# Two-layer hybrid transformer block with convolution, memory attention, windowed attention and experts

A Trainium2 kernel in Tile, and a series of changes to it. Each change is traced through the code, then its result is given.

The first phase normalises `h`, runs a gated 31-tap convolution and memory attention, projects out, runs a gated feed-forward in 11 blocks of 256 columns, and then runs windowed attention with a second projection. The second phase routes 256 tokens to eight experts, gathers up to 128 tokens per expert with one-hot matmuls, and scatters the results back into `h`; a `tc.If` block handles counts above 128. Most projections are three float32r matmuls over high and low halves, accumulated in PSUM and evacuated by ScalarE and VectorE. Weights stream from the sync queue through eight `raw` slots and three slots each of `whi` and `wlo`. Generated semaphores order the engines, and nested `ExitStack` scopes decide which SBUF pools occupy space at the same time.

## The inputs

The reference program's inputs, by name, type and shape:

~~~text
x: float32 [1, 256, 1024]
mem: float32 [1, 256, 1024]
mem_norm_g: float32 [1024]
w_mem_kv: float32 [1024, 512]
mem_k_norm_g: float32 [64]
cv_attn_norm_g: float32 [1, 1024]
cv_w_in: float32 [1, 1024, 1792]
cv_b_glu: float32 [1, 1536]
cv_dw_w: float32 [1, 31, 768]
cv_dw_b: float32 [1, 768]
cv_ln_g: float32 [1, 768]
cv_ln_b: float32 [1, 768]
cv_memq_norm_g: float32 [1, 64]
cv_w_out: float32 [1, 1024, 1024]
cv_ffn_norm_g: float32 [1, 1024]
cv_w_gate: float32 [1, 1024, 2816]
cv_w_up: float32 [1, 1024, 2816]
cv_w_down: float32 [1, 2816, 1024]
sw_attn_norm_g: float32 [1, 1024]
sw_w_in: float32 [1, 1024, 1536]
sw_q_norm_g: float32 [1, 64]
sw_k_norm_g: float32 [1, 64]
sw_sinks: float32 [1, 12]
sw_memq_norm_g: float32 [1, 64]
sw_w_out: float32 [1, 1024, 1024]
sw_ffn_norm_g: float32 [1, 1024]
sw_router: float32 [1, 1024, 8]
sw_we_gate: float32 [1, 8, 1024, 3584]
sw_we_up: float32 [1, 8, 1024, 3584]
sw_we_down: float32 [1, 8, 3584, 1024]
~~~

## The kernel

This version passes the check below.

~~~python
from contextlib import ExitStack
import concourse.bass as bass
import concourse.tile as tile
from concourse import mybir
from concourse._compat import with_exitstack
F32 = mybir.dt.float32
F32R = mybir.dt.float32r
BF16 = mybir.dt.bfloat16
I32 = mybir.dt.int32
U32 = mybir.dt.uint32
AF = mybir.ActivationFunctionType
OP = mybir.AluOpType
AX = mybir.AxisListType
PSUM = bass.MemoryType.PSUM
P = 128
S = 256
D = 1024
KD = D // P
CH = 768
NCT = CH // P
CW = 31
HD = 64
FF = 2816
NE = 8
FE = 3584
FC = 512
QH = 12
KVH = 4
RMS_EPS = 1e-6
LN_EPS = 1e-5
BIG = 1e30
@with_exitstack
def hybrid_kernel(
    ctx: ExitStack, tc: tile.TileContext,
    x, mem, mem_norm_g, w_mem_kv, mem_k_norm_g, cv_attn_norm_g, cv_w_in, cv_b_glu, cv_dw_w, cv_dw_b,
    cv_ln_g, cv_ln_b, cv_memq_norm_g, cv_w_out, cv_ffn_norm_g, cv_w_gate, cv_w_up, cv_w_down,
    sw_attn_norm_g, sw_w_in, sw_q_norm_g, sw_k_norm_g, sw_sinks, sw_memq_norm_g, sw_w_out,
    sw_ffn_norm_g, sw_router, sw_we_gate, sw_we_up, sw_we_down, out,
):
    nc = tc.nc
    act, dve, pool, pe, sp = nc.scalar, nc.vector, nc.gpsimd, nc.tensor, nc.sync
    consts = ctx.enter_context(tc.tile_pool(name="consts", bufs=1))
    raw = ctx.enter_context(tc.tile_pool(name="raw", bufs=8))
    split = ctx.enter_context(tc.tile_pool(name="split", bufs=3))
    sm = ctx.enter_context(tc.tile_pool(name="sm", bufs=4))
    def load_rows(src, nk):
        t = raw.tile([P, 2048], F32, name="raw", tag="raw")
        v = t.rearrange("p (k n) -> p k n", k=nk)
        sp.dma_start(v, src.rearrange("(k p) n -> p k n", p=P))
        return v
    def halves(v, low=None):
        k, n = v.shape[1], v.shape[2]
        hi = split.tile([P, 2048], F32R, name="whi", tag="whi").rearrange("p (k n) -> p k n", k=k)
        lo = split.tile([P, 2048], F32R, name="wlo", tag="wlo").rearrange("p (k n) -> p k n", k=k)
        act.copy(hi, v)
        (low or dve).tensor_tensor(lo, v, hi.bitcast(F32), op=OP.subtract)
        return hi, lo
    def mm3(ps, a, b, first, last):
        ah, al = a
        bh, bl = b
        pe.matmul(ps, ah, bh, start=first, stop=False)
        pe.matmul(ps, al, bh, start=False, stop=False)
        pe.matmul(ps, ah, bl, start=False, stop=last)
    h = consts.tile([P, 2, D], F32, name="h")
    for t in range(2):
        sp.dma_start(h[:, t, :], x[0, t * P:(t + 1) * P, :])
    rows = consts.tile([P, P], F32, name="rows")
    pool.memset(rows, 0.0)
    offs = {}
    r0 = 0
    for name, src, n in (("cvg", cv_attn_norm_g, D), ("bglu", cv_b_glu, 2 * CH), ("dwb", cv_dw_b, CH),
                         ("memg", mem_norm_g, D), ("lng", cv_ln_g, CH), ("lnb", cv_ln_b, CH),
                         ("ffg", cv_ffn_norm_g, D), ("swg", sw_attn_norm_g, D), ("sfg", sw_ffn_norm_g, D)):
        flat = src if len(src.shape) == 1 else src[0]
        act.dma_start(rows[r0:r0 + n // P, :], flat.rearrange("(r c) -> r c", c=P))
        offs[name] = r0
        r0 += n // P
    for name, src in (("hmk", mem_k_norm_g), ("hmq0", cv_memq_norm_g), ("hsq", sw_q_norm_g),
                      ("hsk", sw_k_norm_g), ("hmq1", sw_memq_norm_g)):
        flat = src if len(src.shape) == 1 else src[0]
        two = bass.AP(tensor=flat.tensor, offset=flat.offset, ap=[[0, 2], [1, HD]])
        pool.dma_start(rows[r0:r0 + 1, :].rearrange("p (a d) -> p a d", a=2), two[None])
        offs[name] = r0
        r0 += 1
    sinks = consts.tile([P, QH], F32, name="sinks")
    pool.dma_start(sinks, bass.AP(tensor=sw_sinks.tensor, offset=sw_sinks.offset, ap=[[0, P], [1, QH]]))
    router = consts.tile([P, KD, NE], F32, name="router")
    pool.dma_start(router, sw_router[0].rearrange("(k p) e -> p k e", p=P))
    ident = consts.tile([P, P], F32, name="ident")
    pool.memset(ident, 0.0)
    pool.affine_select(ident, ident, pattern=[[-1, P]], compare_op=OP.not_equal, fill=1.0, base=0,
                       channel_multiplier=1)
    ones = consts.tile([P, P], F32, name="ones")
    pool.memset(ones, 1.0)
    neghalf = consts.tile([P, 16], F32, name="neghalf")
    pool.memset(neghalf, -0.5)
    iota = consts.tile([P, P], F32, name="iota")
    pool.iota(iota, pattern=[[1, P]], base=0, channel_multiplier=0, allow_small_or_imprecise_dtypes=True)
    tri = consts.tile([P, P], F32, name="tri")
    pool.memset(tri, 1.0)
    pool.affine_select(tri, tri, pattern=[[1, P]], compare_op=OP.is_ge, fill=0.0, base=-1,
                       channel_multiplier=-1)
    dist = consts.tile([P, S], F32, name="dist")
    pool.iota(dist, pattern=[[-1, S]], base=P, channel_multiplier=1, allow_small_or_imprecise_dtypes=True)
    pool.affine_select(dist, dist, pattern=[[-1, S]], compare_op=OP.is_ge, fill=BIG, base=P,
                       channel_multiplier=1)
    pool.affine_select(dist, dist, pattern=[[1, S]], compare_op=OP.is_ge, fill=BIG, base=-1,
                       channel_multiplier=-1)
    cols = consts.tile([P, P], F32, name="cols")
    dww = consts.tile([P, NCT, 32], F32, name="dww")
    def col(name, k=0):
        return cols[:, offs[name] + k:offs[name] + k + 1]
    def finish():
        for t in range(2):
            sp.dma_start(out[0, t * P:(t + 1) * P, :], h[:, t, :])
    def powneghalf(ss, n, inv, eps):
        ms = sm.tile([P, 16], F32, name="ms", tag="ms")
        r = sm.tile([P, 16], F32, name="rs", tag="rs")
        pool.tensor_scalar(ms[:, :n], ss, inv, eps, op0=OP.mult, op1=OP.add)
        pool.tensor_tensor(r[:, :n], ms[:, :n], neghalf[:, :n], op=OP.pow)
        return r
    with ExitStack() as ph:
        big = ph.enter_context(tc.tile_pool(name="big", bufs=1))
        xp = ph.enter_context(tc.tile_pool(name="xp", bufs=2))
        wk = ph.enter_context(tc.tile_pool(name="wk", bufs=2))
        pacc = ph.enter_context(tc.tile_pool(name="pacc", bufs=4, space=PSUM))
        pmm = ph.enter_context(tc.tile_pool(name="pmm", bufs=2, space=PSUM))
        ptp = ph.enter_context(tc.tile_pool(name="ptp", bufs=2, space=PSUM))
        def acc_bank(name):
            return pacc.tile([P, 512], F32, name=name, tag="acc")
        def mm_bank(name):
            return pmm.tile([P, 512], F32, name=name, tag="mm")
        def tp_bank(name):
            return ptp.tile([P, 512], F32, name=name, tag="tp")
        l0 = ExitStack()
        big0 = l0.enter_context(tc.tile_pool(name="big0", bufs=1))
        wk0 = l0.enter_context(tc.tile_pool(name="wk0", bufs=2))
        dwt = raw.tile([P, 2048], F32, name="raw", tag="raw")[:, :CH]
        act.dma_start(dwt[:CW, :], cv_dw_w[0])
        pc = tp_bank("pc")
        pe.transpose(pc[:, :r0], rows[:r0, :], ident[:r0, :r0])
        dve.tensor_copy(cols[:, :r0], pc[:, :r0])
        for name in ("hmq0", "hsq", "hmq1"):
            dve.tensor_scalar_mul(col(name), col(name), 0.125)
        pw = tp_bank("pw")
        for c in range(NCT):
            pe.transpose(pw[:, c * 32:c * 32 + CW], dwt[:CW, c * P:(c + 1) * P], ident[:CW, :CW])
        dve.tensor_copy(dww[:, :, :CW],
                        pw[:, :NCT * 32].rearrange("p (c w) -> p c w", c=NCT)[:, :, :CW])
        def scaled(src, dst):
            ss = sm.tile([P, 2], F32, name="ss", tag="ss")
            xn = dst or big.tile([P, 2, D], F32, name="xn", tag="xn")
            junk = [wk.tile([P, D], BF16, name="junk", tag="hsq") for _ in range(2)]
            act.activation(junk[0], src[:, 0, :], AF.Square, accum_out=ss[:, 0:1])
            dve.tensor_tensor_reduce(junk[1], src[:, 1, :], src[:, 1, :], 1.0, 0.0, op0=OP.mult, op1=OP.add,
                                     accum_out=ss[:, 1:2])
            r = powneghalf(ss, 2, 1.0 / D, RMS_EPS)
            for t in range(2):
                dve.tensor_scalar_mul(xn[:, t, :], src[:, t, :], r[:, t:t + 1])
            return xn
        def pair_tile(name):
            hi = xp.tile([P, KD, S], F32R, name=name + "h", tag="xh")
            lo = xp.tile([P, KD, S], F32R, name=name + "l", tag="xl")
            return hi, lo
        def normed_T(src, g, dst=None):
            xn = scaled(src, dst)
            hi, lo = pair_tile("x")
            for kk in range(KD // 2):
                b = tp_bank("xt").rearrange("p (a n) -> p a n", a=2)
                for a in range(2):
                    for t in range(2):
                        pe.transpose(b[:, a, t * P:(t + 1) * P], xn[:, t, (2 * kk + a) * P:(2 * kk + a + 1) * P],
                                     ident)
                for a in range(2):
                    k = 2 * kk + a
                    act.activation(hi[:, k, :], b[:, a, :], AF.Identity, scale=col(g, k))
                    dve.scalar_tensor_tensor(lo[:, k, :], b[:, a, :], col(g, k), hi[:, k, :].bitcast(F32),
                                             op0=OP.mult, op1=OP.subtract)
            return hi, lo
        def head_norm(ps3, nh, dst3):
            sq = wk.tile([P, 512], F32, name="hsq", tag="hsq").rearrange("p (n d) -> p n d", d=HD)[:, :nh, :]
            act.activation(sq, ps3, AF.Square)
            ss = sm.tile([P, 16], F32, name="hss", tag="hss")
            dve.reduce_sum(ss[:, :nh], sq, axis=AX.X)
            r = powneghalf(ss[:, :nh], nh, 1.0 / HD, RMS_EPS)
            return r
        def norm_heads(ps3, nh, dsts):
            r = head_norm(ps3, nh, None)
            for n0, cnt, dst in dsts:
                dve.tensor_tensor(dst, ps3[:, n0:n0 + cnt, :],
                                  r[:, n0:n0 + cnt, None].to_broadcast([P, cnt, HD]), op=OP.mult)
        def heads_T(src, npair, g, dst, t):
            b = tp_bank("ht")
            for q in range(npair):
                pe.transpose(b[:, q * P:(q + 1) * P], src[:, q * P:(q + 1) * P], ident)
            act.activation(dst[:, 0:npair, t * P:(t + 1) * P],
                           b[:, :npair * P].rearrange("p (q n) -> p q n", q=npair), AF.Identity, scale=col(g))
        big1 = None
        def attend(qT, kT, v, nt, dst, slopes=None, sink=None):
            nk = nt * P
            sc = [acc_bank(f"sc{par}") for par in range(2)]
            for par in range(2):
                pe.matmul(sc[par][:, :nk], qT(par), kT(par), start=True, stop=True)
            ne = nk
            nm = sm.tile([P, 2], F32, name="nm", tag="nm")
            if slopes is not None:
                s = big1.tile([P, 2, S + 1], F32, name="s", tag="s", bufs=2)
                ne = nk + 1
                pool.tensor_copy(s[:, :, nk:nk + 1], sink[:, :, None])
                for par in range(2):
                    dve.scalar_tensor_tensor(s[:, par, :nk], dist[:, S - nk:], -slopes[par], sc[par][:, :nk],
                                             op0=OP.mult, op1=OP.add)
                sc = [s[:, 0, :], s[:, 1, :]]
                dve.tensor_reduce(nm, s[:, :, :ne], axis=AX.X, op=OP.max, negate=True)
            else:
                for par in range(2):
                    dve.tensor_reduce(nm[:, par:par + 1], sc[par][:, :ne], axis=AX.X, op=OP.max, negate=True)
            den = sm.tile([P, 2], F32, name="den", tag="den")
            pr = wk.tile([P, 2, S + 1], F32, name="pr", tag="pr")
            for par in range(2):
                act.activation(pr[:, par, :ne], sc[par][:, :ne], AF.Exp, bias=nm[:, par:par + 1],
                               accum_out=den[:, par:par + 1])
            rden = sm.tile([P, 2], F32, name="rden", tag="rden")
            dve.reciprocal(rden, den)
            for par in range(2):
                dve.tensor_scalar_mul(pr[:, par, :nk], pr[:, par, :nk], rden[:, par:par + 1])
            b = tp_bank("pt")
            for t in range(nt):
                for par in range(2):
                    o = (t * 2 + par) * P
                    pe.transpose(b[:, o:o + P], pr[:, par, t * P:(t + 1) * P], ident)
            pT = wk.tile([P, 512], F32, name="pT", tag="pT")
            act.copy(pT[:, :nt * 2 * P], b[:, :nt * 2 * P])
            for par in range(2):
                for t in range(nt):
                    o = (t * 2 + par) * P
                    pe.matmul(dst[par * HD:(par + 1) * HD, :], v(par, t), pT[:, o:o + P],
                              start=(t == 0), stop=(t == nt - 1))
        def evac_pair(hi, lo, ps):
            act.copy(hi, ps)
            dve.tensor_tensor(lo, ps, hi.bitcast(F32), op=OP.subtract)
        def mem_attend(qT, cT, n):
            b = mm_bank("mo").rearrange("p (q n) -> p q n", n=P)
            for q in range(2):
                attend(lambda par: qT[par * HD:(par + 1) * HD, q, n * P:(n + 1) * P],
                       lambda par: mkT[par * HD:(par + 1) * HD, q, :],
                       lambda par, t: mv[:, t, (2 * q + par) * HD:(2 * q + par + 1) * HD], 2, b[:, q, :])
            evac_pair(cT[0][:, 6:8, n * P:(n + 1) * P], cT[1][:, 6:8, n * P:(n + 1) * P], b[:, 0:2, :])
        def project_out(units, cT, order):
            acc = [[acc_bank(f"wo{t}{n}") for n in range(2)] for t in range(2)]
            for i, u in enumerate(order):
                w = units(u)
                for j in range(2):
                    for t in range(2):
                        for n in range(2):
                            mm3(acc[t][n], [c[:, 2 * u + j, t * P:(t + 1) * P] for c in cT],
                                [c[:, j, n * 512:(n + 1) * 512] for c in w],
                                i == 0 and j == 0, i == len(order) - 1 and j == 1)
            add_residual(acc)
        def add_residual(acc):
            for t in range(2):
                for n in range(2):
                    hs = h[:, t, n * 512:(n + 1) * 512]
                    dve.tensor_tensor(hs, acc[t][n], hs, op=OP.add)
        x0 = normed_T(h, "cvg")
        memx = big.tile([P, 2, D], F32, name="memx", tag="xn")
        pool.dma_start(memx, mem[0].rearrange("(t p) d -> p t d", p=P))
        PAD = CW - 1
        u = big0.tile([P, NCT, PAD + S], F32, name="u")
        pool.memset(u[:, :, :PAD], 0.0)
        cv = big0.tile([P, NCT, S], F32, name="cv")
        for i in range(3):
            wa = halves(load_rows(cv_w_in[0][:, i * 256:(i + 1) * 256], KD), pool)
            wg = halves(load_rows(cv_w_in[0][:, CH + i * 256:CH + (i + 1) * 256], KD), pool)
            for j in range(2):
                c = 2 * i + j
                pa, pg = mm_bank("pa")[:, :S], mm_bank("pg")[:, :S]
                for ps, w in ((pa, wa), (pg, wg)):
                    for k in range(KD):
                        mm3(ps, [m[:, k, j * P:(j + 1) * P] for m in w], [m[:, k, :] for m in x0],
                            k == 0, k == KD - 1)
                sg = wk0.tile([P, S], F32, name="sg", tag="sg")
                act.activation(sg, pg, AF.Sigmoid, bias=col("bglu", NCT + c))
                dve.scalar_tensor_tensor(u[:, c, PAD:], pa, col("bglu", c), sg, op0=OP.add, op1=OP.mult)
                dve.tensor_scalar(cv[:, c, :], u[:, c, 0:S], dww[:, c, 0:1], col("dwb", c),
                                  op0=OP.mult, op1=OP.add)
                for tap in range(1, CW):
                    dve.scalar_tensor_tensor(cv[:, c, :], u[:, c, tap:tap + S], dww[:, c, tap:tap + 1],
                                             cv[:, c, :], op0=OP.mult, op1=OP.add)
        mT = normed_T(memx, "memg", memx)
        mkT = big.tile([P, 2, S], F32, name="mkT")
        mv = big.tile([P, 2, 256], F32, name="mv")
        wkv = [halves(load_rows(w_mem_kv[i * 512:(i + 1) * 512, :], 4), pool) for i in range(2)]
        for t in range(2):
            ps = acc_bank("pkv")
            for k in range(KD):
                mm3(ps, [m[:, k, t * P:(t + 1) * P] for m in mT], [m[:, k % 4, :] for m in wkv[k // 4]],
                    k == 0, k == KD - 1)
            act.copy(mv[:, t, :], ps[:, 256:])
            kn = wk.tile([P, 256], F32, name="kn", tag="kn")
            norm_heads(ps[:, :256].rearrange("p (n d) -> p n d", d=HD), 4,
                       [(0, 4, kn.rearrange("p (n d) -> p n d", d=HD))])
            heads_T(kn, 2, "hmk", mkT, t)
        c0 = pair_tile("c")
        wq = halves(load_rows(cv_w_in[0][:, 2 * CH:], KD), pool)
        q0T = big0.tile([P, 2, S], F32, name="mqT", tag="mqT")
        for t in range(2):
            ps = acc_bank("pmq")
            for k in range(KD):
                mm3(ps[:, :256], [m[:, k, t * P:(t + 1) * P] for m in x0], [m[:, k, :] for m in wq],
                    k == 0, k == KD - 1)
            qn = wk.tile([P, 256], F32, name="qn", tag="kn")
            norm_heads(ps[:, :256].rearrange("p (n d) -> p n d", d=HD), 4,
                       [(0, 4, qn.rearrange("p (n d) -> p n d", d=HD))])
            heads_T(qn, 2, "hmq0", q0T, t)
        for n in range(2):
            mem_attend(q0T, c0, n)
        pm = mm_bank("pmean")[:, :S]
        for c in range(NCT):
            pe.matmul(pm, ones, cv[:, c, :], start=(c == 0), stop=(c == NCT - 1))
        mean = wk0.tile([P, S], F32, name="mean", tag="mean", bufs=1)
        act.mul(mean, pm, 1.0 / CH)
        pv = mm_bank("pvar")
        for c in range(NCT):
            dve.tensor_tensor(cv[:, c, :], cv[:, c, :], mean, op=OP.subtract)
            sq = wk0.tile([P, S], F32, name="csq", tag="csq")
            act.activation(sq, cv[:, c, :], AF.Square)
            pe.matmul(pv[:, :S], ones, sq, start=(c == 0), stop=(c == NCT - 1))
        vr = wk0.tile([1, S], F32, name="vr", tag="vr", bufs=1)
        act.copy(vr, pv[0:1, :S])
        pcl = mm_bank("pcl")
        for t in range(2):
            pe.matmul(pcl[:, t:t + 1], vr[0:1, t * P:(t + 1) * P], ones[0:1, 0:1], start=True, stop=True)
        vs = sm.tile([P, 2], F32, name="vs", tag="ss")
        dve.tensor_copy(vs, pcl[:, 0:2])
        rv = powneghalf(vs, 2, 1.0 / CH, LN_EPS)
        pr_ = mm_bank("prs")
        for t in range(2):
            dg = wk0.tile([P, P], F32, name="dg", tag="dg")
            dve.tensor_scalar_mul(dg, ident, rv[:, t:t + 1])
            pe.matmul(pr_[:, t * P:(t + 1) * P], ones, dg, start=True, stop=True)
        for c in range(NCT):
            y = cv[:, c, :]
            dve.tensor_tensor(y, y, pr_[:, :S], op=OP.mult)
            act.activation(y, y, AF.Silu, scale=col("lng", c), bias=col("lnb", c))
            evac_pair(c0[0][:, c, :], c0[1][:, c, :], y)
        l0.close()
        project_out(lambda q: halves(load_rows(cv_w_out[0][q * 256:(q + 1) * 256, :], 2)), c0, (3, 0, 1, 2))
        xf = normed_T(h, "ffg")
        lf = ExitStack()
        wkf = lf.enter_context(tc.tile_pool(name="wkf", bufs=2))
        acc = [[acc_bank(f"ff{t}{n}") for n in range(2)] for t in range(2)]
        NB = FF // 256
        def ff_down(i, hid):
            w = halves(load_rows(cv_w_down[0][i * 256:(i + 1) * 256, :], 2))
            for j in range(2):
                for t in range(2):
                    for n in range(2):
                        mm3(acc[t][n], [m[:, j, t * P:(t + 1) * P] for m in hid],
                            [m[:, j, n * 512:(n + 1) * 512] for m in w],
                            i == 0 and j == 0, i == NB - 1 and j == 1)
        prev = None
        for i in range(NB):
            wg = halves(load_rows(cv_w_gate[0][:, i * 256:(i + 1) * 256], KD))
            wu = halves(load_rows(cv_w_up[0][:, i * 256:(i + 1) * 256], KD))
            hh = wkf.tile([P, 2, S], F32R, name="hh", tag="hh")
            hl = wkf.tile([P, 2, S], F32R, name="hl", tag="hl")
            for j in range(2):
                pg, pu = mm_bank("fg")[:, :S], mm_bank("fu")[:, :S]
                for ps, w in ((pg, wg), (pu, wu)):
                    for k in range(KD):
                        mm3(ps, [m[:, k, j * P:(j + 1) * P] for m in w], [m[:, k, :] for m in xf],
                            k == 0, k == KD - 1)
                sg = wkf.tile([P, S], F32, name="fsg", tag="sg")
                act.activation(sg, pg, AF.Silu)
                hx = wkf.tile([P, S], F32, name="hx", tag="hx")
                dve.tensor_tensor(hx, sg, pu, op=OP.mult)
                evac_pair(hh[:, j, :], hl[:, j, :], hx)
            if prev is not None:
                ff_down(*prev)
            prev = (i, (hh, hl))
        ff_down(*prev)
        lf.close()
        add_residual(acc)
        x1 = normed_T(h, "swg")
        c1 = pair_tile("d")
        big1 = ph.enter_context(tc.tile_pool(name="big1", bufs=1))
        kTs = big1.tile([P, 2, S], F32, name="kTs")
        vs_ = big1.tile([P, 2, 256], F32, name="vsw")
        q1T = big1.tile([P, 6, S], F32, name="q1T")
        mq1T = big1.tile([P, 2, S], F32, name="mq1T", tag="mqT")
        qn1 = [big1.tile([P, 6 * P], F32, name=f"qn1{t}") for t in range(2)]
        def qdst(t, kp, par, j0, cnt):
            return qn1[t][:, kp * 384:(kp + 1) * 384].rearrange("p (j a d) -> p j a d", a=2, d=HD)[
                :, j0:j0 + cnt, par, :]
        for blk in (2, 1, 0):
            w = [halves(load_rows(sw_w_in[0][i * 512:(i + 1) * 512, blk * 512:(blk + 1) * 512], 4))
                 for i in range(2)]
            for t in range(2):
                ps = acc_bank("pin")
                for k in range(KD):
                    mm3(ps, [m[:, k, t * P:(t + 1) * P] for m in x1], [m[:, k % 4, :] for m in w[k // 4]],
                        k == 0, k == KD - 1)
                p3 = ps.rearrange("p (n d) -> p n d", d=HD)
                if blk == 2:
                    act.copy(vs_[:, t, :], ps[:, :256])
                    qn = wk.tile([P, 256], F32, name="qn", tag="kn")
                    norm_heads(p3[:, 4:8, :], 4, [(0, 4, qn.rearrange("p (n d) -> p n d", d=HD))])
                    heads_T(qn, 2, "hmq1", mq1T, t)
                elif blk == 1:
                    kn = wk.tile([P, 256], F32, name="kn", tag="kn")
                    norm_heads(p3, 8, [(0, 1, qdst(t, 1, 0, 2, 1)), (1, 3, qdst(t, 1, 1, 0, 3)),
                                       (4, 4, kn.rearrange("p (n d) -> p n d", d=HD))])
                    heads_T(kn, 2, "hsk", kTs, t)
                else:
                    norm_heads(p3, 8, [(0, 3, qdst(t, 0, 0, 0, 3)), (3, 3, qdst(t, 0, 1, 0, 3)),
                                       (6, 2, qdst(t, 1, 0, 0, 2))])
                    heads_T(qn1[t][:, :384], 3, "hsq", q1T[:, 0:3, :], t)
                    heads_T(qn1[t][:, 384:], 3, "hsq", q1T[:, 3:6, :], t)
            if blk == 2:
                for n in range(2):
                    mem_attend(mq1T, c1, n)
        slope = [2.0 ** (-8.0 * (i + 1.0) / QH) for i in range(QH)]
        for n in range(2):
            for kp in range(2):
                b = mm_bank("so").rearrange("p (q n) -> p q n", n=P)
                for j in range(3):
                    heads = [6 * kp + j, 6 * kp + 3 + j]
                    nt = n + 1
                    attend(lambda par: q1T[par * HD:(par + 1) * HD, kp * 3 + j, n * P:(n + 1) * P],
                           lambda par: kTs[par * HD:(par + 1) * HD, kp, :nt * P],
                           lambda par, t: vs_[:, t, (2 * kp + par) * HD:(2 * kp + par + 1) * HD],
                           nt, b[:, j, :], slopes=[slope[i] for i in heads], sink=sinks[:, heads[0]:heads[1] + 1:3])
                evac_pair(c1[0][:, kp * 3:kp * 3 + 3, n * P:(n + 1) * P],
                          c1[1][:, kp * 3:kp * 3 + 3, n * P:(n + 1) * P], b[:, 0:3, :])
        def swa_unit(q):
            t = raw.tile([P, 2048], F32, name="raw", tag="raw").rearrange("p (k n) -> p k n", k=2)
            w = sw_w_out[0]
            if q == 3:
                sp.dma_start(t, w[CH:, :].rearrange("(k p) n -> p k n", p=P))
            else:
                tiles = [(c // 3, c % 3) for c in (2 * q, 2 * q + 1)]
                for par in range(2):
                    b0, b1 = [(6 * kp + 3 * par + j) * HD for kp, j in tiles]
                    sp.dma_start(t[par * HD:(par + 1) * HD],
                                 bass.AP(tensor=w.tensor, offset=w.offset + b0 * D,
                                         ap=[[D, HD], [(b1 - b0) * D, 2], [1, D]]))
            return halves(t)
        project_out(swa_unit, c1, (3, 0, 1, 2))
    with ExitStack() as ph:
        one = ph.enter_context(tc.tile_pool(name="one", bufs=1))
        mw = ExitStack()
        wk = mw.enter_context(tc.tile_pool(name="mwk", bufs=2))
        pgu = ph.enter_context(tc.tile_pool(name="pgu", bufs=4, space=PSUM))
        py = ph.enter_context(tc.tile_pool(name="py", bufs=2, space=PSUM))
        pt = ph.enter_context(tc.tile_pool(name="pt", bufs=2, space=PSUM))
        def bank(name):
            return pt.tile([P, 512], F32, name=name, tag="t")
        ss = sm.tile([P, 2], F32, name="mss", tag="ss")
        hn = one.tile([P, 2, D], F32, name="hn")
        act.activation(hn[:, 0, :], h[:, 0, :], AF.Square, accum_out=ss[:, 0:1])
        dve.tensor_tensor_reduce(hn[:, 1, :], h[:, 1, :], h[:, 1, :], 1.0, 0.0, op0=OP.mult, op1=OP.add,
                                 accum_out=ss[:, 1:2])
        r = powneghalf(ss, 2, 1.0 / D, RMS_EPS)
        hh = one.tile([P, 2, D], F32R, name="hnh")
        hl = one.tile([P, 2, D], F32R, name="hnl")
        for t in range(2):
            dve.tensor_scalar_mul(hn[:, t, :], h[:, t, :], r[:, t:t + 1])
        xT = one.tile([P, KD, S], F32, name="xT")
        pl = bank("pl")
        for kk in range(KD // 2):
            b = pgu.tile([P, 512], F32, name="rt", tag="gu").rearrange("p (a n) -> p a n", a=2)
            for a in range(2):
                k = 2 * kk + a
                for t in range(2):
                    pe.transpose(b[:, a, t * P:(t + 1) * P], hn[:, t, k * P:(k + 1) * P], ident)
                act.activation(xT[:, k, :], b[:, a, :], AF.Identity, scale=col("sfg", k))
        for t in range(2):
            for k in range(KD):
                pe.matmul(pl[:, t * NE:(t + 1) * NE], xT[:, k, t * P:(t + 1) * P], router[:, k, :],
                          start=(k == 0), stop=(k == KD - 1))
        for t in range(2):
            act.copy(hh[:, t, :], hn[:, t, :])
            dve.tensor_tensor(hl[:, t, :], hn[:, t, :], hh[:, t, :].bitcast(F32), op=OP.subtract)
        lg = one.tile([P, 2, NE], F32, name="lg")
        dve.tensor_copy(lg, pl[:, :2 * NE].rearrange("p (t e) -> p t e", t=2))
        mx = one.tile([P, 2, 8], F32, name="mx")
        ix = one.tile([P, 2, 8], U32, name="ix")
        ixf = one.tile([P, 2, 2], F32, name="ixf")
        gts = one.tile([P, 2, 2], F32, name="gts")
        dif = one.tile([P, 2, 1], F32, name="dif")
        eul = one.tile([P, 2], F32, name="eul")
        oh = one.tile([P, 2, 2, NE], F32, name="oh")
        G = one.tile([P, 2, NE], F32, name="G")
        M = one.tile([P, 2, NE], F32, name="M")
        posm = one.tile([P, 2, NE], F32, name="posm")
        pool.memset(eul, 2.718281828459045)
        for t in range(2):
            dve.max(mx[:, t, :], lg[:, t, :])
            dve.max_index(ix[:, t, :], mx[:, t, :], lg[:, t, :])
        dve.tensor_copy(ixf, ix[:, :, 0:2])
        dve.tensor_tensor(dif, mx[:, :, 1:2], mx[:, :, 0:1], op=OP.subtract)
        for t in range(2):
            for i in range(2):
                dve.tensor_scalar(oh[:, t, i, :], iota[:, :NE], ixf[:, t, i:i + 1], None, op0=OP.is_equal)
        dve.tensor_tensor(M, oh[:, :, 0, :], oh[:, :, 1, :], op=OP.add)
        pp = bank("pp")
        pe.matmul(pp[:, 0:NE], tri, M[:, 0, :], start=True, stop=True)
        pe.matmul(pp[:, NE:2 * NE], tri, M[:, 1, :], start=True, stop=False)
        pe.matmul(pp[:, NE:2 * NE], ones, M[:, 0, :], start=False, stop=True)
        pe.matmul(pp[:, 2 * NE:3 * NE], ones, M[:, 0, :], start=True, stop=False)
        pe.matmul(pp[:, 2 * NE:3 * NE], ones, M[:, 1, :], start=False, stop=True)
        dve.scalar_tensor_tensor(posm, pp[:, :2 * NE].rearrange("p (t e) -> p t e", t=2), 1.0, M,
                                 op0=OP.add, op1=OP.mult)
        dve.tensor_scalar_add(posm, posm, -1.0)
        top = one.tile([P, 1], F32, name="top")
        dve.reduce_max(top, pp[:, 2 * NE:3 * NE], axis=AX.X)
        topi = one.tile([P, 1], I32, name="topi")
        dve.tensor_copy(topi, top)
        ex = one.tile([P, 2], F32, name="ex")
        pool.tensor_tensor(ex, eul, dif[:, :, 0], op=OP.pow)
        den = one.tile([P, 2], F32, name="gden")
        dve.tensor_scalar_add(den, ex, 1.0)
        dve.reciprocal(gts[:, :, 0], den)
        dve.tensor_tensor(gts[:, :, 1], ex, gts[:, :, 0], op=OP.mult)
        for t in range(2):
            dve.tensor_scalar_mul(G[:, t, :], oh[:, t, 0, :], gts[:, t, 0:1])
            dve.scalar_tensor_tensor(G[:, t, :], oh[:, t, 1, :], gts[:, t, 1:2], G[:, t, :],
                                     op0=OP.mult, op1=OP.add)
        NCK = FE // FC
        SUB = FC // P
        state = {}
        def gather(e):
            Pm = wk.tile([P, 2, P], F32R, name="Pm", tag="Pm")
            for t in range(2):
                dve.tensor_scalar(Pm[:, t, :], iota, posm[:, t, e:e + 1], None, op0=OP.is_equal)
            xh = wk.tile([P, KD, P], F32R, name="xeh", tag="xeh")
            xl = wk.tile([P, KD, P], F32R, name="xel", tag="xel")
            for kk in range(KD // 4):
                b = bank("ga").rearrange("p (k n) -> p k n", k=4)
                for a in range(4):
                    k = kk * 4 + a
                    i = 0
                    for t in range(2):
                        for part in (hh, hl):
                            pe.matmul(b[:, a, :], part[:, t, k * P:(k + 1) * P], Pm[:, t, :],
                                      start=(i == 0), stop=(i == 3))
                            i += 1
                for a in range(4):
                    k = kk * 4 + a
                    act.activation(xh[:, k, :], b[:, a, :], AF.Identity, scale=col("sfg", k))
                    dve.scalar_tensor_tensor(xl[:, k, :], b[:, a, :], col("sfg", k), xh[:, k, :].bitcast(F32),
                                             op0=OP.mult, op1=OP.subtract)
            b = bank("pmt")
            for t in range(2):
                pe.transpose(b[:, t * P:(t + 1) * P], Pm[:, t, :].bitcast(F32), ident)
            PT = wk.tile([P, 2 * P], F32R, name="PT", tag="PT")
            act.copy(PT, b[:, :2 * P])
            return (xh, xl), PT
        def gate_up(e, c, xe):
            ps = []
            for w in (sw_we_gate, sw_we_up):
                b = pgu.tile([P, 512], F32, name="gu", tag="gu")
                for i in range(2):
                    wp = halves(load_rows(w[0, e, i * 512:(i + 1) * 512, c * FC:(c + 1) * FC], 4))
                    for k in range(4):
                        mm3(b, [m[:, i * 4 + k, :] for m in xe], [m[:, k, :] for m in wp],
                            i == 0 and k == 0, i == 1 and k == 3)
                ps.append(b)
            sg = wk.tile([P, FC], F32, name="msg", tag="msg")
            act.activation(sg, ps[0], AF.Silu)
            hx = wk.tile([P, FC], F32, name="mhx", tag="mhx")
            dve.tensor_tensor(hx, sg, ps[1], op=OP.mult)
            return hx
        def down(e, c, hx, y):
            b = bank("ht")
            for j in range(SUB):
                pe.transpose(b[:, j * P:(j + 1) * P], hx[:, j * P:(j + 1) * P], ident)
            th = wk.tile([P, FC], F32R, name="mth", tag="mth")
            tl = wk.tile([P, FC], F32R, name="mtl", tag="mtl")
            act.copy(th, b)
            dve.tensor_tensor(tl, b, th.bitcast(F32), op=OP.subtract)
            for i in range(2):
                r0 = c * FC + i * 256
                wp = halves(load_rows(sw_we_down[0, e, r0:r0 + 256, :], 2))
                for j in range(2):
                    q = i * 2 + j
                    for n in range(2):
                        mm3(y[n], [m[:, q * P:(q + 1) * P] for m in (th, tl)],
                            [m[:, j, n * 512:(n + 1) * 512] for m in wp],
                            c == 0 and q == 0, c == NCK - 1 and q == SUB - 1)
        def scatter(e, y, PT):
            for n in range(2):
                yh = wk.tile([P, 512], F32R, name="yh", tag="yh")
                yl = wk.tile([P, 512], F32R, name="yl", tag="yl")
                act.copy(yh, y[n])
                dve.tensor_tensor(yl, y[n], yh.bitcast(F32), op=OP.subtract)
                for t in range(2):
                    b = bank("sc")
                    pe.matmul(b, PT[:, t * P:(t + 1) * P], yh, start=True, stop=False)
                    pe.matmul(b, PT[:, t * P:(t + 1) * P], yl, start=False, stop=True)
                    hs = h[:, t, n * 512:(n + 1) * 512]
                    dve.scalar_tensor_tensor(hs, b, G[:, t, e:e + 1], hs, op0=OP.mult, op1=OP.add)
        nexp = NE
        steps = [(e, c) for e in range(nexp) for c in range(NCK)]
        xe = {0: gather(0)}
        ys = {}
        prev = None
        def finish_step(pe_, pc_, hx):
            if pc_ == 0:
                ys[pe_] = [py.tile([P, 512], F32, name=f"y{n}", tag=f"y{n}", bufs=1) for n in range(2)]
            down(pe_, pc_, hx, ys[pe_])
            if pc_ == NCK - 1:
                scatter(pe_, ys[pe_], xe[pe_][1])
        for e, c in steps:
            hx = gate_up(e, c, xe[e][0])
            if c == 2 and e + 1 < nexp:
                xe[e + 1] = gather(e + 1)
            if prev is not None:
                finish_step(*prev)
            prev = (e, c, hx)
        finish_step(*prev)
        hn_parts = (hh, hl)
        mw.close()
        wk = ph.enter_context(tc.tile_pool(name="owk", bufs=2))
        cnt = nc.values_load(topi[0:1, 0:1], min_val=0, max_val=S,
                             skip_runtime_bounds_check_because="a count of 256 tokens")
        with tc.If(cnt > P):
            for e in range(NE):
                Pm = wk.tile([P, 2, P], F32, name="oPm", tag="oPm")
                for t in range(2):
                    dve.tensor_scalar(Pm[:, t, :], iota, float(P), posm[:, t, e:e + 1], op0=OP.add,
                                      op1=OP.is_equal)
                xo = wk.tile([P, KD, P], F32, name="xo", tag="xo", bufs=1)
                for k in range(KD):
                    b = bank("oga")
                    i = 0
                    for t in range(2):
                        for part in hn_parts:
                            pe.matmul(b[:, :P], part[:, t, k * P:(k + 1) * P].bitcast(F32), Pm[:, t, :],
                                      start=(i == 0), stop=(i == 3))
                            i += 1
                    act.activation(xo[:, k, :], b[:, :P], AF.Identity, scale=col("sfg", k))
                b = bank("opt")
                for t in range(2):
                    pe.transpose(b[:, t * P:(t + 1) * P], Pm[:, t, :], ident)
                PT = wk.tile([P, 2 * P], F32, name="oPT", tag="oPT")
                act.copy(PT, b[:, :2 * P])
                y = [py.tile([P, 512], F32, name=f"oy{n}", tag=f"y{n}", bufs=1) for n in range(2)]
                for c in range(NCK):
                    ps = []
                    for w in (sw_we_gate, sw_we_up):
                        b = pgu.tile([P, 512], F32, name="ogu", tag="gu")
                        for i in range(2):
                            wp = load_rows(w[0, e, i * 512:(i + 1) * 512, c * FC:(c + 1) * FC], 4)
                            for k in range(4):
                                pe.matmul(b, xo[:, i * 4 + k, :], wp[:, k, :], start=(i == 0 and k == 0),
                                          stop=(i == 1 and k == 3))
                        ps.append(b)
                    sg = wk.tile([P, FC], F32, name="osg", tag="msg")
                    act.activation(sg, ps[0], AF.Silu)
                    hx = wk.tile([P, FC], F32, name="ohx", tag="mhx")
                    dve.tensor_tensor(hx, sg, ps[1], op=OP.mult)
                    b = bank("oht")
                    for j in range(SUB):
                        pe.transpose(b[:, j * P:(j + 1) * P], hx[:, j * P:(j + 1) * P], ident)
                    th = wk.tile([P, FC], F32, name="oth", tag="oth")
                    act.copy(th, b)
                    for i in range(2):
                        q0 = c * FC + i * 256
                        wp = load_rows(sw_we_down[0, e, q0:q0 + 256, :], 2)
                        for j in range(2):
                            q = i * 2 + j
                            for n in range(2):
                                pe.matmul(y[n], th[:, q * P:(q + 1) * P], wp[:, j, n * 512:(n + 1) * 512],
                                          start=(c == 0 and q == 0), stop=(c == NCK - 1 and q == SUB - 1))
                for n in range(2):
                    yo = wk.tile([P, 512], F32, name="yo", tag="yo")
                    act.copy(yo, y[n])
                    for t in range(2):
                        b = bank("osc")
                        pe.matmul(b, PT[:, t * P:(t + 1) * P], yo, start=True, stop=True)
                        hs = h[:, t, n * 512:(n + 1) * 512]
                        dve.scalar_tensor_tensor(hs, b, G[:, t, e:e + 1], hs, op0=OP.mult, op1=OP.add)
        finish()
_INS = ["x", "mem", "mem_norm_g", "w_mem_kv", "mem_k_norm_g", "cv_attn_norm_g", "cv_w_in", "cv_b_glu",
        "cv_dw_w", "cv_dw_b", "cv_ln_g", "cv_ln_b", "cv_memq_norm_g", "cv_w_out", "cv_ffn_norm_g",
        "cv_w_gate", "cv_w_up", "cv_w_down", "sw_attn_norm_g", "sw_w_in", "sw_q_norm_g", "sw_k_norm_g",
        "sw_sinks", "sw_memq_norm_g", "sw_w_out", "sw_ffn_norm_g", "sw_router", "sw_we_gate", "sw_we_up",
        "sw_we_down"]
_OUTS = [((1, 256, 1024), "float32")]
def kernel(**inputs):
    import numpy as _np
    import concourse.bacc as _bacc
    import concourse.tile as _tile
    from concourse import mybir as _mybir
    from concourse.bass_utils import run_bass_kernel_spmd as _run
    nc = _bacc.Bacc("TRN2", target_bir_lowering=False, num_devices=1)
    arrays, args = {}, []
    for name in _INS:
        a = _np.ascontiguousarray(inputs[name])
        arrays[f"in_{name}_dram"] = a
        args.append(nc.dram_tensor(f"in_{name}_dram", a.shape, _mybir.dt.from_np(a.dtype), kind="ExternalInput").ap())
    for i, (shape, dtype) in enumerate(_OUTS):
        dt = _mybir.dt.from_np(_np.dtype(dtype))
        args.append(nc.dram_tensor(f"out_{i}_dram", shape, dt, kind="ExternalOutput").ap())
    with _tile.TileContext(nc) as tc:
        hybrid_kernel(tc, *args)
    r = _run(nc, [arrays], core_ids=[0])
    return r.results[0]["out_0_dram"]
~~~

## The check

Each version is built for the chip and then run in the instruction-level simulator with its race detector on. The run must end, and the outputs must be finite and agree with the reference within bounds. A version can fail by a data race (a PSUM bank conflict among them), a semaphore race, a deadlock, NaN or inf, wrong values, a read of memory that it has not written, or a refusal by the build. The simulator fills memory that was never written with NaN and refuses most reads of bytes that still belong to an earlier tile. Tile gives a tile its slot at its first write; tiles of one tag take their slots in the order in which the code first writes them, while other ready work may be reordered; a deadlock over slots is found when the kernel is built.

## Change 1, to the kernel above

~~~diff
--- before.py
+++ after.py
@@ -318,7 +318,7 @@
         pm = mm_bank("pmean")[:, :S]
         for c in range(NCT):
             pe.matmul(pm, ones, cv[:, c, :], start=(c == 0), stop=(c == NCT - 1))
-        mean = wk0.tile([P, S], F32, name="mean", tag="mean", bufs=1)
+        mean = wk.tile([P, S], F32, name="mean", tag="mean", bufs=1)
         act.mul(mean, pm, 1.0 / CH)
         pv = mm_bank("pvar")
         for c in range(NCT):
~~~

The change allocates `mean` from `wk`, which stays open to the end of the first phase, instead of from `wk0`, which `l0.close()` releases. Two things are to be checked: whether `mean` holds its values until the last of the six subtractions from `cv` has read it, and whether `wk` with the added buffer fits in SBUF beside every pool open with it, `big1` included.

`act.mul(mean, pm, 1.0 / CH)` writes the tile once, and six `dve.tensor_tensor(cv[:, c, :], cv[:, c, :], mean, op=OP.subtract)` read it. Each subtraction depends on that write, so VectorE waits for ScalarE. No other tile of `wk` carries the tag `mean`, so its single slot is never handed on while `wk` is open. The values hold.

In KiB per partition, with tiles rounded up to 32 bytes, `consts` takes 13.125, `raw` 64, `split` 48 and `sm` 1.25. `big` adds 12 and `xp` 32. In `wk`, two slots each of `hsq`, `pr`, `pT` and `kn` take 14.0625, and `mean` makes it 15.0625. The sum is 185.4375.

With `big0` at 14.71875 and `wk0` at 6 the total is 206.15625. After `l0.close()`, `wkf` with 12 gives 197.4375. After `lf.close()`, `big1` with 22.0625 gives 207.5. The Trainium skill's page "SBUF — State Buffer" puts the usable space at about 208, so every stage of the phase fits.

Verdict: it passes the check.

Result: the version passed the check.

## Change 2, to the kernel above

~~~diff
--- before.py
+++ after.py
@@ -371,9 +371,9 @@
                     for k in range(KD):
                         mm3(ps, [m[:, k, j * P:(j + 1) * P] for m in w], [m[:, k, :] for m in xf],
                             k == 0, k == KD - 1)
-                sg = wkf.tile([P, S], F32, name="fsg", tag="sg")
+                sg = wk.tile([P, S], F32, name="fsg", tag="sg")
                 act.activation(sg, pg, AF.Silu)
-                hx = wkf.tile([P, S], F32, name="hx", tag="hx")
+                hx = wk.tile([P, S], F32, name="hx", tag="hx")
                 dve.tensor_tensor(hx, sg, pu, op=OP.mult)
                 evac_pair(hh[:, j, :], hl[:, j, :], hx)
             if prev is not None:
~~~

The change allocates the feed-forward tiles `fsg` and `hx` from `wk` instead of `wkf`, keeping their tags and shapes. Two things are to be checked: whether `wk` with the tags `sg` and `hx` added fits in SBUF together with `big1` after `lf.close()`, and whether each `sg` and `hx` slot is read by its last consumer before a later iteration writes it.

In KiB per partition, `consts` takes 13.125, `raw` 64, `split` 48, `sm` 1.25, `big` 12 and `xp` 32. `wk` takes 14.0625 for `hsq`, `pr`, `pT` and `kn`; two 1 KiB slots each for `sg` and `hx` make it 18.0625. The sum is 188.4375, and `big1` with 22.0625 brings it to 210.5. The Trainium skill's page "SBUF — State Buffer" puts the usable space at about 208, so this place fails.

Each `sg` is read once, by the product into `hx`, and each `hx` by the two instructions of `evac_pair`. The 22 tiles of either tag rotate over two slots, each handed on only after these reads. This place holds.

The shortage is met earlier, though. `wk` is entered before `l0` and keeps its whole reservation while `l0` is open. `big0` with 14.71875 raises the sum to 203.15625, and `wk0` needs 7 for `sg`, `mean`, `csq`, `vr` and `dg`, giving 210.15625. `wk0` takes space before `big1`, so the build stops at `wk0`.

Verdict: the build refuses it.

Result: the version was refused by the build.

~~~text
ValueError: Not enough space for pool "wk0" with 7 kb per partition, max_allocated=0 in MemoryType.SB. There was 4.6875 kb per partition left
  Pool allocated at kernel.py:137
  line 708, in kernel: hybrid_kernel(tc, *args)
~~~

## Change 3, on top of change 1

~~~diff
--- before.py
+++ after.py
@@ -279,7 +279,7 @@
                     for k in range(KD):
                         mm3(ps, [m[:, k, j * P:(j + 1) * P] for m in w], [m[:, k, :] for m in x0],
                             k == 0, k == KD - 1)
-                sg = wk0.tile([P, S], F32, name="sg", tag="sg")
+                sg = wk.tile([P, S], F32, name="sg", tag="sg")
                 act.activation(sg, pg, AF.Sigmoid, bias=col("bglu", NCT + c))
                 dve.scalar_tensor_tensor(u[:, c, PAD:], pa, col("bglu", c), sg, op0=OP.add, op1=OP.mult)
                 dve.tensor_scalar(cv[:, c, :], u[:, c, 0:S], dww[:, c, 0:1], col("dwb", c),
~~~

The change allocates the convolution gate tile `sg` from `wk` instead of `wk0`, with the same tag and shape, while `mean` already lives in `wk`. Two things are to be checked: whether each `sg` slot is read by the write of `u` before its next sigmoid overwrites it, and whether `wk`, now holding both `sg` slots and `mean`, fits in SBUF beside `big1`.

Each `sg` is written by the sigmoid and read once, by the `dve.scalar_tensor_tensor` that writes `u[:, c, PAD:]`. Six tiles rotate over two slots, so the third sigmoid takes the first tile's slot and waits for that read. `fsg` has the same tag but belongs to `wkf`. This place holds.

In KiB per partition, `consts` takes 13.125, `raw` 64, `split` 48, `sm` 1.25, `big` 12 and `xp` 32. `wk` holds 14.0625 for `hsq`, `pr`, `pT` and `kn`, 1 for `mean` and 2 for `sg`, so 17.0625. The sum is 187.4375. While `l0` is open, `big0` with 14.71875 and `wk0` with 4 bring it to 206.15625, inside the roughly 208 usable on the Trainium skill's page "SBUF — State Buffer".

`l0.close()` returns those two pools, but `mean` and `sg` stay reserved in `wk`. `big1` then asks for `kTs` 2, `vsw` 2, `q1T` 6, `mqT` 2, both `qn1` tiles 6 and two `s` slots 4.0625: 22.0625 in all. The total is 209.5, so `big1` cannot be placed.

Verdict: the build refuses it.

Result: the version was refused by the build.

~~~text
ValueError: Not enough space for pool "big1" with 22.0625 kb per partition, max_allocated=0 in MemoryType.SB. There was 20.40625 kb per partition left
  Pool allocated at kernel.py:387
  line 708, in kernel: hybrid_kernel(tc, *args)
~~~
